# Input loads moved ahead of the critical section in a column sum that uses a ring buffer

A Trainium2 kernel in Tile, reviewed for correctness before it was run.

## The reference

~~~python
import numpy as np
def setup_inputs():
    batch, seq, dim = 32, 1024, 2048
    return {
        "grad_output": np.random.randn(batch, seq, dim).astype(np.float32),
    }
def reference(grad_output: np.ndarray) -> np.ndarray:
    return np.sum(grad_output, axis=(0, 1)).astype(np.float32)
import numpy as _np_drawn
_drawn = setup_inputs
def setup_inputs():
    _np_drawn.random.seed(23049383)
    return _drawn()
~~~

## The kernel before

This version passed the check below.

~~~python
from contextlib import ExitStack
import concourse.bass as bass
import concourse.tile as tile
from concourse import mybir
from concourse._compat import with_exitstack
P = 128
ROWS = 8
RING = 3
TAIL = (4, 2, 1)
GROUPS = 4
PIECE = 512
QUEUE = "sync"
@with_exitstack
def kernel_body(
    ctx: ExitStack,
    tc: tile.TileContext,
    grad_output: bass.AP,
    out: bass.AP,
):
    nc = tc.nc
    fp32 = mybir.dt.float32
    D = out.shape[-1]
    flat = grad_output.rearrange("b s d -> (b s) d")
    R = flat.shape[0]
    assert R % (P * ROWS) == 0 and D % PIECE == 0 and sum(TAIL) + 1 == ROWS
    n_bulk = R // (P * ROWS) - 1
    n_loop = n_bulk // RING
    left = D - PIECE
    J = D // PIECE
    c = PIECE // GROUPS
    G = P // GROUPS
    W = ROWS * D
    add = mybir.AluOpType.add
    io = ctx.enter_context(tc.tile_pool(name="io", bufs=1))
    psum = ctx.enter_context(
        tc.tile_pool(name="psum", bufs=1, space=bass.MemoryType.PSUM)
    )
    ring = io.tile([P, RING * W], fp32, name="ring")
    ones = io.tile([P, P], fp32, name="ones")
    zero = io.tile([P, 8], fp32, name="zero")
    part = io.tile([P, c], fp32, name="part")
    resl = io.tile([P, (J - 1) * c], fp32, name="resl")
    resr = io.tile([P, c], fp32, name="resr")
    acc = psum.tile([P, J * c], fp32, name="acc")
    last = psum.tile([P, J * c], fp32, name="last")
    sem = tc.alloc_semaphore
    full = [sem(f"full{s}") for s in range(RING)]
    tail = [sem(f"tail{k}") for k in range(len(TAIL) + 2)]
    cons, folded, free = sem("cons"), sem("folded"), sem("free")
    summed, kept, copied, stored = sem("summed"), sem("kept"), sem("copied"), sem("stored")
    load = getattr(nc, QUEUE)
    def matmuls(dst, row, j0, j1, start=False, stop=False):
        pieces = row.rearrange("p (j g x) -> p g j x", g=GROUPS, x=c)
        for g in range(GROUPS):
            ins = nc.tensor.matmul(
                dst[g * G : (g + 1) * G, : (j1 - j0) * c],
                lhsT=ones[:, :G],
                rhs=pieces[:, g, j0:j1, :],
                start=start,
                stop=stop,
                tile_position=(0, g * G),
                skip_group_check=True,
            )
        return ins
    with tc.tile_critical():
        for i in range(n_bulk):
            s = i % RING
            if i >= RING:
                load.wait_ge(free, i - RING + 1)
            load.dma_start(
                out=ring[:, s * W : (s + 1) * W],
                in_=flat[i * P * ROWS : (i + 1) * P * ROWS].rearrange(
                    "(p m) d -> p (m d)", p=P
                ),
            ).then_inc(full[s], 16)
        s = n_bulk % RING
        load.wait_ge(free, n_bulk - RING + 1)
        rows, r = [], 0
        base = n_bulk * P * ROWS
        for k, m in enumerate(TAIL):
            load.dma_start(
                out=ring[:, s * W + r * D : s * W + (r + m) * D],
                in_=flat[base + r * P : base + (r + m) * P].rearrange(
                    "(p m) d -> p (m d)", p=P
                ),
            ).then_inc(tail[k], 16)
            rows.append([ring[:, s * W + q * D : s * W + (q + 1) * D] for q in range(r, r + m)])
            r += m
        final = ring[:, s * W + r * D : s * W + (r + 1) * D]
        src = flat[base + r * P :]
        load.dma_start(out=final[:, :left], in_=src[:, :left]).then_inc(tail[-2], 16)
        load.dma_start(out=final[:, left:], in_=src[:, left:]).then_inc(tail[-1], 16)
        nc.vector.memset(ones[:], 1.0)
        nc.vector.memset(zero[:], 0.0).then_inc(cons, 1)
        def fold(s):
            nc.vector.wait_ge(full[s], 16).then_inc(full[s], -16)
            m = ROWS // 2
            while m:
                if m < ROWS // 2:
                    nc.vector.drain()
                ins = nc.vector.tensor_tensor(
                    out=ring[:, s * W : s * W + m * D],
                    in0=ring[:, s * W : s * W + m * D],
                    in1=ring[:, s * W + m * D : s * W + 2 * m * D],
                    op=add,
                )
                m //= 2
            ins.then_inc(folded, 1)
        with nc.vector.Fori(0, n_loop):
            for s in range(RING):
                fold(s)
        for i in range(n_loop * RING, n_bulk):
            fold(i % RING)
        nc.tensor.addr_align(256, max_nops=0)
        nc.tensor.wait_ge(cons, 1)
        nc.tensor.matmul(
            acc[:, : zero.shape[-1]], lhsT=ones[:], rhs=zero[:], start=True, stop=False,
            skip_group_check=True,
        )
        def sum_fold(s):
            nc.tensor.wait_ge(folded, 1).then_inc(folded, -1)
            matmuls(acc, ring[:, s * W : s * W + D], 0, J).then_inc(free, 1)
        with nc.tensor.Fori(0, n_loop):
            for s in range(RING):
                sum_fold(s)
        for k in range(len(TAIL)):
            if k == len(TAIL) - 1:
                for i in range(n_loop * RING, n_bulk):
                    sum_fold(i % RING)
            nc.tensor.wait_ge(tail[k], 16)
            for row in rows[k]:
                ins = matmuls(acc, row, 0, J)
        ins.then_inc(summed, 1)
        nc.tensor.wait_ge(tail[-2], 16)
        nc.tensor.wait_ge(kept, 1)
        matmuls(acc, final, 0, J - 1, stop=True).then_inc(summed, 1)
        nc.tensor.wait_ge(tail[-1], 16)
        matmuls(last, final, J - 1, J, start=True, stop=True).then_inc(summed, 1)
        pieces = out.rearrange("(j g x) -> g j x", g=GROUPS, x=c)
        nc.vector.wait_ge(summed, 1)
        nc.vector.tensor_copy(out=part[:], in_=acc[:, (J - 1) * c :]).then_inc(kept, 1)
        nc.scalar.wait_ge(summed, 2)
        nc.scalar.copy(out=resl[:], in_=acc[:, : (J - 1) * c]).then_inc(copied, 1)
        nc.scalar.wait_ge(copied, 1)
        nc.scalar.dma_start(
            out=pieces[:, : J - 1, :],
            in_=resl[::G, :].rearrange("g (j x) -> g j x", x=c),
        ).then_inc(stored, 16)
        nc.vector.wait_ge(kept, 1)
        nc.vector.wait_ge(summed, 3)
        nc.vector.tensor_tensor(
            out=resr[:], in0=last[:, :c], in1=part[:], op=add
        ).then_inc(cons, 1)
        nc.sync.wait_ge(cons, 2)
        nc.sync.dma_start(out=pieces[:, J - 1, :], in_=resr[::G, :]).then_inc(stored, 16)
        nc.sync.wait_ge(stored, 32)
_INS = ['grad_output']
_OUTS = [((2048,), 'float32')]
def kernel(**inputs):
    import numpy as _np
    import concourse.bacc as _bacc
    import concourse.tile as _tile
    from concourse import mybir as _mybir
    from concourse.bass_utils import run_bass_kernel_spmd as _run
    nc = _bacc.Bacc("TRN2", target_bir_lowering=False, num_devices=1)
    arrays, args = {}, []
    for name in _INS:
        a = _np.ascontiguousarray(inputs[name])
        if a.dtype.kind in "iu":
            a = a.astype(_np.int64)
        arrays[f"in_{name}_dram"] = a
        args.append(nc.dram_tensor(f"in_{name}_dram", a.shape, _mybir.dt.from_np(a.dtype), kind="ExternalInput").ap())
    for i, (shape, dtype) in enumerate(_OUTS):
        dt = _mybir.dt.from_np(_np.dtype(dtype))
        args.append(nc.dram_tensor(f"out_{i}_dram", shape, dt, kind="ExternalOutput").ap())
    with _tile.TileContext(nc) as tc:
        kernel_body(tc, *args)
    r = _run(nc, [arrays], core_ids=[0])
    got = tuple(r.results[0][f"out_{i}_dram"] for i in range(len(_OUTS)))
    return got[0]
~~~

## The change

The kernel sums a [32, 1024, 2048] fp32 tensor over its first two axes. It streams row blocks through a three-slot SBUF ring, folds eight rows to one on VectorE, and adds across partitions on TensorE with a ones matrix into PSUM. This version issues all the input DMAs on the sync queue before `tc.tile_critical()`, so that Tile handles the loads as ordinary instructions and the critical section holds only the compute and the stores. The hand-written semaphores `full`, `tail` and `free` still pace the ring.

~~~diff
--- before.py
+++ after.py
@@ -61,36 +61,36 @@
                 tile_position=(0, g * G),
                 skip_group_check=True,
             )
         return ins
+    for i in range(n_bulk):
+        s = i % RING
+        if i >= RING:
+            load.wait_ge(free, i - RING + 1)
+        load.dma_start(
+            out=ring[:, s * W : (s + 1) * W],
+            in_=flat[i * P * ROWS : (i + 1) * P * ROWS].rearrange(
+                "(p m) d -> p (m d)", p=P
+            ),
+        ).then_inc(full[s], 16)
+    s = n_bulk % RING
+    load.wait_ge(free, n_bulk - RING + 1)
+    rows, r = [], 0
+    base = n_bulk * P * ROWS
+    for k, m in enumerate(TAIL):
+        load.dma_start(
+            out=ring[:, s * W + r * D : s * W + (r + m) * D],
+            in_=flat[base + r * P : base + (r + m) * P].rearrange(
+                "(p m) d -> p (m d)", p=P
+            ),
+        ).then_inc(tail[k], 16)
+        rows.append([ring[:, s * W + q * D : s * W + (q + 1) * D] for q in range(r, r + m)])
+        r += m
+    final = ring[:, s * W + r * D : s * W + (r + 1) * D]
+    src = flat[base + r * P :]
+    load.dma_start(out=final[:, :left], in_=src[:, :left]).then_inc(tail[-2], 16)
+    load.dma_start(out=final[:, left:], in_=src[:, left:]).then_inc(tail[-1], 16)
     with tc.tile_critical():
-        for i in range(n_bulk):
-            s = i % RING
-            if i >= RING:
-                load.wait_ge(free, i - RING + 1)
-            load.dma_start(
-                out=ring[:, s * W : (s + 1) * W],
-                in_=flat[i * P * ROWS : (i + 1) * P * ROWS].rearrange(
-                    "(p m) d -> p (m d)", p=P
-                ),
-            ).then_inc(full[s], 16)
-        s = n_bulk % RING
-        load.wait_ge(free, n_bulk - RING + 1)
-        rows, r = [], 0
-        base = n_bulk * P * ROWS
-        for k, m in enumerate(TAIL):
-            load.dma_start(
-                out=ring[:, s * W + r * D : s * W + (r + m) * D],
-                in_=flat[base + r * P : base + (r + m) * P].rearrange(
-                    "(p m) d -> p (m d)", p=P
-                ),
-            ).then_inc(tail[k], 16)
-            rows.append([ring[:, s * W + q * D : s * W + (q + 1) * D] for q in range(r, r + m)])
-            r += m
-        final = ring[:, s * W + r * D : s * W + (r + 1) * D]
-        src = flat[base + r * P :]
-        load.dma_start(out=final[:, :left], in_=src[:, :left]).then_inc(tail[-2], 16)
-        load.dma_start(out=final[:, left:], in_=src[:, left:]).then_inc(tail[-1], 16)
         nc.vector.memset(ones[:], 1.0)
         nc.vector.memset(zero[:], 0.0).then_inc(cons, 1)
         def fold(s):
             nc.vector.wait_ge(full[s], 16).then_inc(full[s], -16)
~~~

## The check

The check is the build for the chip, then a run in the instruction-level simulator with its race detector on. The run must end, and the outputs must be finite and agree with the reference within bounds. The ways it can end:

A. it passes
B. a data race: two accesses to the same memory (SBUF, PSUM or DRAM) that nothing orders, a PSUM bank conflict among them
C. a semaphore race: a wait that different increments can meet, or an increment or clear that is not ordered with a wait and can change what the wait sees
D. deadlock or hang: instructions wait on each other for ever, whether the build finds the cycle, the simulator stops, or the run times out
E. NaN or inf turns up in an output or on the way
F. wrong values: finite, but they differ from the reference by more than the check allows
G. a read of memory that was never written or still holds another tile's data, or an access out of bounds
H. the build refuses the kernel: no space, an operand or instruction that the hardware rules do not allow, or a check of the builder such as low-precision accumulation
I. the chip stops the program with an error

## The review, before the run

Sizes. R = 32768, so `n_bulk` = 31, `n_loop` = 10, J = 4, c = 128 and W = 16384. The ring takes 192 KiB per partition. With the small tiles the total is about 195 KiB, under the roughly 208 KiB usable. `acc` and `last` each hold 512 fp32, one PSUM bank each. None of this changed.

Semaphore counts by hand. Load i ≥ 3 waits `free >= i - 2`, and `free` rises by one per `sum_fold`, 31 in all. The tail block goes to slot 1 and waits for 29, the release of block 28, which last used slot 1. `fold` waits `full[s]` at 16 and subtracts 16 before that slot can be reloaded, so `full[s]` never holds two loads. `folded` is raised and lowered once per block, and each `tail` semaphore is used once. `cons` goes 1 then 2, `summed` reaches 3, and `stored` reaches 32. As a hand-synchronised program the counts balance.

Compute. The fold halves 4, 2, 1 with `nc.vector.drain()` between dependent steps. The zero matmul with `start=True` on all 128 partitions clears the bits of `acc`'s bank; later matmuls accumulate. `last` has its own bank. VectorE reads the last quarter of `acc` before the `kept` wait lets TensorE write that bank again, and ScalarE reads it after `summed` is 2. These lines are the same as in the version that passed.

Ordering of the moved loads. This is the place that deserves the least trust. All the loads used to sit in the same critical section as their consumers, so only the written semaphores ordered the two sides. Now `load.dma_start(out=ring[:, s * W : (s + 1) * W], ...)` is an ordinary Tile instruction, and Tile records it as a write of `ring`. The critical section is scheduled as one unit that reads and writes `ring` on VectorE and reads it on TensorE. Tile therefore has a RAW and WAW edge from the loads to that unit, and has the unit wait until every earlier load of the ring has landed, including loads 28 to 30 and the five tail DMAs. Tile draws no dependency from the pacing expressed through `free`.

Trip by trip. Loads 0, 1 and 2 need no release and fill the slots. Before load 3 the code has `load.wait_ge(free, i - RING + 1)`, a wait for `free >= 1`. The only increment of `free` is `matmuls(acc, ring[:, s * W : s * W + D], 0, J).then_inc(free, 1)`, inside the critical section. That matmul needs `folded`, which comes from `fold`, also inside. The section cannot start its ring work until loads 3 to 30 and the tail have finished, and these are queued behind the wait on `free` if Tile keeps the written order. Then `free` stays 0. Sync then waits for TensorE, while VectorE and TensorE wait for sync's DMAs.

Ways out. The ring has three slots against 31 bulk blocks plus the tail, so the loads cannot all finish without a release. Hoisting the waits on the sync queue leaves the cycle in place. Only dropping Tile's edge on `ring` would remove it, and nothing in the code asks for that. The WAW edges between loads of one slot add waits but no release.

Other possible first failures. The loads now carry a user increment by `then_inc` as well as whatever completion increment Tile adds, and bare `wait_ge` calls stand outside a critical section. The builder might refuse either, which is the main alternative. If the scheduler moved loads ahead of their bare waits, slots could be overwritten or `full[s]` could accumulate. Numerics are unchanged: fp32 adds with ones as weights.

Chances: A 3%, B 3%, C 4%, D 67%, E 1%, F 1%, G 2%, H 18%, I 1%.

Forecast: D

## The result

The version deadlocked.

~~~text
DeadlockException: Deadlock detected!
  line 176, in kernel: with _tile.TileContext(nc) as tc:
~~~

## Why

**The fault.** The change takes the input loads and their waits out of `with tc.tile_critical():` and leaves in the section the instructions that release the ring slots.

**Code order.** The loop with `load.wait_ge(free, i - RING + 1)` and `load.dma_start(...)` now comes first. The critical section comes after it. The only increment of `free` is in that section: `matmuls(acc, ring[:, s * W : s * W + D], 0, J).then_inc(free, 1)`.

**The waits, counted.** With `n_bulk` = 31 and `RING` = 3, trips 0, 1 and 2 have no wait. Trip 3 waits for `free` at 1, and trip 30 for 28. The tail block then waits through `load.wait_ge(free, n_bulk - RING + 1)`, for 29. So 29 waits on `free` stand in front of the section, and no increment does.

**The cycle.** The wait of trip 3 on the sync queue, earlier in the code, waits for the later section to raise `free`. The section's folds and matmuls read `ring`. Outside the section, the loads are ordinary Tile instructions that write `ring`. Tile tracks read-after-write and write-after-write dependencies, and the section is atomic for scheduling. It therefore has to follow every load before it. The waits on `free` need the section, the section waits for the loads, and nothing in front of the section raises `free`.

The message fits. It points at `with _tile.TileContext(nc) as tc:`, and Tile schedules while that context exits. The deadlock was found during the build, before any simulated run.

**What the evidence does not settle.** The message names no instruction and no semaphore. Dependencies through `ring` are the most direct account of why the section cannot start early. A second route is possible: the section also contains `nc.sync.wait_ge(cons, 2)` and the last store, on the same sync queue as the loads. If the section must take all its engines together, a queue stopped at the wait could hold it back even without an edge on `ring`. Both routes end at the same wait on `free`. Whether the builder would otherwise accept `then_inc` and bare waits outside a critical section is also open.

**Repair.** No separate repair is shown. The smallest one puts the line `with tc.tile_critical():` back above the bulk load loop and indents the loads and the tail under it. That text is the version before, which passed the check. It removes the cause and does not merely quiet the checker. Trip 3 then waits only for the release of block 0; that needs `folded`, which needs `full[0]`, which the first load raises. No step in that chain needs a later load.

Leaving only trips 0 to 2 outside would avoid the waits on `free` there. Whether Tile then builds it is not known (not run).

The fold, the matmuls, the PSUM handling and the stores are identical in both versions; what changed is which side of the section's edge the loads stand on. The hand-written counts balance in both.

## On a chip

The build stopped, so no program reached a chip. If the waits were emitted as argued, the sync queue and the compute engines would wait for each other for ever; the Trainium skill's page "Debugging Trainium Hangs" lists an unsatisfiable set of semaphore waits among the causes of a kernel hang. That rests on the code and that page, not on a chip run.

## The review in hindsight

The review was right. The deciding step was to set the release against its place in the code: "The only increment of `free` is `matmuls(acc, ring[:, s * W : s * W + D], 0, J).then_inc(free, 1)`, inside the critical section", with the waits for it now in front of that section. It also separated the hand-written counts, which balance, from the edges Tile adds.

One sentence claims too much: "Only dropping Tile's edge on `ring` would remove it". The section also holds `nc.sync.wait_ge(cons, 2)`, on the same queue as the loads. If the section takes its engines together, the cycle could close there too, and the review did not examine this. Moving the loads back into the section removes the cycle by either route, as the version before shows.

The builder refusal given 18% is not what ended this run; whether a later step of the build would refuse `then_inc` or bare waits outside the section is not shown.

## What to carry to other kernels

When instructions move across the edge of a `tile_critical` block, list each hand-written semaphore and check on which side its waits and its increments now stand. A wait in front of the block that only the block can meet becomes a cycle as soon as the block must follow the waiting instructions. A ring paced by hand should keep its producer and its consumer in one section, as the version that passed does.
